# A change to a kernel

A Trainium2 kernel in raw Bass. Each change is traced through the code before it is run; then its result is given, and at the end why.

## The inputs

From the reference program:

~~~python
D_MODEL = 1024
BATCH = 1
SEQ = 512
DEPTH = 2
CHUNK = 64
Q_BLOCK = 128
EPS = 1e-6
NEG_INF = -1e30
MLA_HEADS = 8
QK_NOPE = 64
QK_ROPE = 32
V_HEAD = 64
Q_LORA = 256
KV_LORA = 128
ROPE_THETA = 10000.0
MLA_WIDTH = MLA_HEADS * V_HEAD
POOL_WINDOWS = (2, 4, 8, 16)
POOL_GROUPS = 4
POOL_GROUP_DIM = 64
POOL_WIDTH = POOL_GROUPS * POOL_GROUP_DIM
POOL_MAX_WIN = 16
SGU_BLOCK = 128
SGU_GROUPS = 4
SGU_GROUP_DIM = 64
SGU_WIDTH = SGU_GROUPS * SGU_GROUP_DIM
CONV_K = 3
CONV_WIDTH = 256
N_BRANCH = 4
D_FF = ((8 * D_MODEL + 3 * 256 - 1) // (3 * 256)) * 256
IN_SIZES = (Q_LORA, KV_LORA, QK_ROPE, POOL_WIDTH, SGU_WIDTH, SGU_WIDTH,
            CONV_WIDTH, CONV_WIDTH, CONV_WIDTH, N_BRANCH * D_MODEL)
IN_WIDTH = sum(IN_SIZES)
DEPTH_2 = 1
GRID_W = 64
CTX_LEN = 256
NA_HEADS = 8
NA_HEAD_DIM = 64
NA_WIN_ROWS = 8
NA_WIN_COLS = 16
GLA_HEADS = 4
GLA_DK = 64
GLA_DV = 128
GLA_GATE_RANK = 16
GLA_GATE_TAU = 16.0
GLA_LOG_ALPHA_MIN = -1.0
GLA_CHUNK = 64
N_MOD = 6
def setup_inputs(seed=0):
    out = dict(first_inputs(seed))
    for name, value in second_inputs(seed + 1).items():
        if name != "x":
            out[name + "_2"] = value
    return out
def setup_inputs(seed=0):
    import zlib
    import numpy as np
    out = dict(_drawn_inputs(seed))
    spreads = {}
    factors = {'g_cq': 7.263,
     'g_ckv': 4.575,
     'ctx_2': 5.787,
     'c_ctx_2': 3.493,
     'b_mod_2': 6.276,
     'norm1_g_2': 8.0,
     'norm2_g_2': 8.0,
     'na_q_norm_g_2': 8.0,
     'na_k_norm_g_2': 8.0,
     'na_rpb_2': 8.0,
     'gla_w_alpha_2': 6.223,
     'gla_b_alpha_2': 4.224,
     'gla_norm_g_2': 8.0,
     'w_branch_na_2': 2.981}
    for name, (base, spread) in spreads.items():
        noise = np.random.default_rng([zlib.crc32(name.encode()), seed]).standard_normal(out[name].shape)
        drawn = base * np.exp(spread * noise) if base else spread * noise
        out[name] = __import__('jax').numpy.asarray(drawn.astype(out[name].dtype))
    for name, factor in factors.items():
        out[name] = (out[name] * factor).astype(out[name].dtype)
    return out
~~~

## The kernel

This version passes the check below. Parts that the changes do not touch are left out, as marked.

~~~python
import numpy as np
import concourse.bass as bass
from concourse import mybir
from contextlib import ExitStack
F32 = mybir.dt.float32
F32R = mybir.dt.float32r
ALU = mybir.AluOpType
ACT = mybir.ActivationFunctionType
AXX = mybir.AxisListType.X
P, S, D, KT, TT = 128, 512, 1024, 8, 4
DEPTH, HEADS, FT, CTX = 2, 8, 22, 256
EPS = 1e-6
SCALE_MLA = (64 + 32) ** -0.5
BL = 140
B_CQ, B_KR, B_PIN, B_SU, B_SV, B_CVC, B_CVX, B_CVB = 0, (3, 5), (4, 6), 7, 9, 11, 13, 16
B_UQN, B_UQR, B_UKV, B_HEAD, B_BRA, B_OUT, B_FFN, B_DOWN = 15, 18, 19, 20, 52, 64, 72, 116
# ... lines 17 to 19 left out
USES = [("early", tuple(EARLY_BANK.count(b) for b in range(8))), ("head", (16, 16, 16, 4, 0, 0, 0, 0)),
        ("bra", (4, 4, 4, 4, 0, 0, 0, 0)), ("out", (2, 2, 2, 2, 0, 0, 0, 0)), ("ffn", (11, 11, 11, 11, 0, 0, 0, 0)),
        ("down", (2, 2, 2, 2, 0, 0, 0, 0))]
FIRST_USE, _t = {}, [0] * 8
for _name, _n in USES:
    FIRST_USE[_name] = tuple(_t)
    _t = [a + b for a, b in zip(_t, _n)]
# ... lines 27 to 33 stand in the diff
B2_NA, B2_BRA, B2_OUT, B2_FFN = B2 + N_EARLY, B2 + N_EARLY + 12, B2 + N_EARLY + 24, B2 + N_EARLY + 32
EARLY_2 = [(n, None) for n in ("lr_c", "kgc0", "zc0", "zc1", "zc2", "zc3")]
EARLY_2 += [("lr", 0), ("kg0", 1)] + [(n, None) for n in ("z0", "z1", "z2", "z3", "ks0")]
EARLY_2 += [("kg1", 2), ("kgc1", 2), ("ks1", None)]
EARLY_2 += [(f"vg{j}", 6) for j in range(6)]
# ... lines 39 to 47 left out
IN_TILES = [[(f"att{2 * p + h}_{d}", None) for d in range(2) for h in range(2)] for p in range(2)]
# ... lines 49 to 81 left out
C_IDENT, C_ONES, C_ROPE, C_INV, C_WIN, C_EPS, C_MASKQ, C_MASKK, N_CONST = 0, 128, 256, 768, 800, 802, 803, 931, 1059
class Count:
    def __init__(self, sem):
        self.sem, self.base, self.n, self.outer = sem, 0, 0, []
# ... lines 86 to 97 left out
def build(nc, io):
    NB = io["weights"].shape[0]
    ctx = ExitStack()
    with ctx:
# ... lines 102 to 110 left out
        resid = keep("resid", [P, KT, S])
        act_hi_at, act_lo_at = top[0], top[0] + KT * S * 4
        act_hi, act_lo = keep("act_hi", [P, KT, S], F32R), keep("act_lo", [P, KT, S], F32R)
        w_raw = keep("w_raw", [P, 2, 1024])
        w_hi, w_lo = keep("w_hi", [P, 2, 1024], F32R), keep("w_lo", [P, 2, 1024], F32R)
        tmp = keep("tmp", [P, 4, S])
        params_at = top[0]
        params = keep("params", [P, N_PARAM])
        const = keep("const", [P, N_CONST])
        spread = keep("spread", [P, 8, P])
        root, rroot = keep("root", [P, 8]), keep("rroot", [P, 8])
# ... lines 122 to 126 left out
        cs = keep("cs", [P, 2, 8])
        g_pre = keep("g_pre", [P, 8])
        pick = keep("pick", [P, 8])
# ... lines 130 to 154 left out
        early, _ = region(mix_end[0])
# ... lines 156 to 174 left out
        merge, _ = region(mrg_at)
        mrg_hi, mrg_lo = at("mrg_hi", [P, KT, S], phase + 16384, F32R), merge("mrg_lo", [P, KT, S], F32R)
        raw_hi, raw_lo = at("raw_hi", [P, KT, S], phase, F32R), at("raw_lo", [P, KT, S], phase + KT * S * 4, F32R)
# ... lines 178 to 181 left out
        mod_acc = at("mod_acc", [P, 32, P], act_lo_at)
        high, _ = region(rows_pos[0] + 2 * FT * S * 4)
# ... lines 184 to 188 left out
        y_root, y_rroot = spread[:, 0, :], spread[:, 1, :]
# ... lines 190 to 193 left out
        rstd_row, root_row = squares
# ... lines 195 to 216 left out
        bias = lay("bias", [P, 4, TT, 256], 40)
# ... lines 218 to 234 left out
        ident, ones = const[:, C_IDENT:C_IDENT + P], const[:, C_ONES:C_ONES + P]
        rope = const[:, C_ROPE:C_ROPE + S]
        inv16 = const[:, C_INV:C_INV + 32].rearrange("p (c t) -> p c t", c=2)
        eps = const[:, C_EPS:C_EPS + 1]
# ... lines 239 to 243 left out
        bank = [ctx.enter_context(nc.psum_tensor(f"bank{i}", [P, 512], F32)) for i in range(8)]
        square_acc = bank[5][:, :]
        def sem(name):
            return ctx.enter_context(nc.semaphore(name))
        const_loaded, params_loaded = sem("const_loaded"), sem("params_loaded")
        x_loaded = [sem(f"x_loaded{k}") for k in range(KT)]
        raw_loaded = [sem("raw_loaded0"), sem("raw_loaded1")]
        hi_split, blocks_split, blocks_done = sem("hi_split"), sem("blocks_split"), sem("blocks_done")
        bank_free = [sem(f"bank_free{b}") for b in range(8)]
        x_ready = sem("x_ready")
        y_sq, y_sum, root_done, spread_done, bc_done = (sem(n) for n in (
            "y_sq", "y_sum", "root_done", "spread_done", "bc_done"))
        x_sq, x_summed, x_root = sem("x_sq"), sem("x_summed"), sem("x_root")
# ... lines 257 to 263 stand in the diff
            k_rope_ready = (sem(n) for n in (
                "pooled_ready", "sv_root", "vn_ready", "conv_ready", "small_done", "sgu_ready", "br_hi_ready",
                "br_lo_ready", "q_rope_ready", "k_rope_ready"))
        staged, scored, negmax_ready, prob_ready, prob_turned, prob_t_ready, pv_done, acc_ready = (sem(n) for n in (
            "staged", "scored", "negmax_ready", "prob_ready", "prob_turned", "prob_t_ready", "pv_done", "acc_ready"))
# ... lines 269 to 274 left out
        cs_loaded, cs_ready, mod_used, mods_done, mod_ready = (sem(n) for n in (
            "cs_loaded", "cs_ready", "mod_used", "mods_done", "mod_ready"))
        mod_loaded = [sem(f"mod_loaded{j}") for j in range(4)]
        g_pre_loaded, ident_placed = sem("g_pre_loaded"), sem("ident_placed")
# ... lines 279 to 309 left out
        block = ctx.enter_context(nc.Block())
        @block.sync
        def _(sp):
            weights = io["weights"]
            mods = io["mods"]
# ... lines 315 to 324 stand in the diff
                    for j in range(4):
                        load(BL * l + B_DOWN + 4 * i + j, j % 2)
                        n = 24 * l + 4 * i + j
                        sp.wait_ge(mod_used, n + 3)
                        sp.dma_start(mod_raw[:, j % 2, :], mods[n]).then_inc(mod_loaded[j], 16)
            sp.dma_start(swap, io["swap"]).then_inc(swap_loaded, 16)
            with sp.Fori(B2 // 2, NB // 2) as i:
                for j in range(2):
                    load(2 * i + j, j)
            for b in range(NB // 2 * 2, NB):
                load(b, b % 2)
        @block.gpsimd
        def _(pool):
            def split(b, j):
                nc.gpsimd.tensor_tensor(w_hi[:, j, :], w_raw[:, j, :], one[:, 0:1].to_broadcast([P, 1024]), ALU.mult)\
                    .then_inc(hi_split, 1)
                pool.wait_ge(hi_split, b + 1)
                nc.gpsimd.tensor_tensor(w_lo[:, j, :], w_raw[:, j, :], w_hi[:, j, :].bitcast(F32),
# ... lines 343 to 352 stand in the diff
                        pool.wait_ge(raw_loaded[j], 16 * i + 16)
                        pool.wait_ge(blocks_done, 2 * i + j - 1)
                        split(2 * i + j, j)
            def add_scaled_rows(n):
                for k in range(KT):
                    pool.wait_ge(row_scaled, 8 * n + k + 1)
                    nc.gpsimd.tensor_tensor(resid[:, k, :], resid[:, k, :], tmp[:, k % 4, :], ALU.add)\
                        .then_inc(x_ready, 1)
# ... lines 361 to 366 left out
            for b in range(NB // 2 * 2, NB):
                pool.wait_ge(raw_loaded[b % 2], 16 * (b // 2 + 1))
                pool.wait_ge(blocks_done, b - 1)
                split(b, b % 2)
        @block.tensor
        def _(pe):
# ... lines 373 to 382 left out
            def take(b):
                pe.wait_ge(blocks_split, b + 3)
            def free(b, n):
                pe.wait_ge(bank_free[b], n + 1)
            def strip_sums(out, rows, start=True, stop=True):
                for g in range(TT):
                    last = mm(out[32 * g:32 * g + 32, :], ones[:, 0:32], rows[:, g * P:g * P + P], start=start, stop=stop)
                return last
            def strip_rows(out, strips):
                for g in range(TT):
                    last = mm(out[:, g * P:g * P + P], ident[:, 32 * g:32 * g + 1].to_broadcast([P, P]), strips,
                              start=True, stop=True)
                return last
# ... lines 396 to 398 left out
            def y_norm_last(n):
                pe.wait_ge(y_sq, 8 * n + 8)
                strip_sums(bank[7][:, 0:P], squares[1], start=False).then_inc(y_sum, 1)
# ... lines 402 to 404 left out
            def y_norm_spread(n):
                pe.wait_ge(spread_done, n + 1)
                strip_rows(bank[6], y_rroot).then_inc(bc_done, 1)
            def x_norm_sum(n, k):
                pe.wait_ge(x_sq, 8 * n + k + 1 - KT + len(SQUARED_BY_ACT))
                mm(bank[7][:, :], ones, squares[k % 2], start=(k == 0), stop=(k == KT - 1)).then_inc(x_summed, 1)
            def x_norm_added(n):
                pe.wait_ge(x_summed, 8 * n + KT - 1 + 2)
                strip_sums(bank[7][:, 0:P], sum_sq, stop=False)
            def x_norm_rest(n):
                pe.wait_ge(x_sq, 8 * n + len(SQUARED_BY_ACT))
                strip_sums(bank[7][:, 0:P], squares[(KT - 1) % 2], start=False).then_inc(x_summed, 1)
            def x_norm_total(n):
                pe.wait_ge(x_summed, 8 * n + KT - 1 + 2)
                mm(bank[7][:, :], ones, row_squares[:, KT - 2, :], start=True, stop=True).then_inc(x_summed, 1)
# ... lines 420 to 424 left out
            def high_parts(out, slot, tile, rows_hi, rows_lo, start):
                mm(out, w_hi[:, slot, tile * P:tile * P + P], rows_hi, start=start, stop=False)
                mm(out, w_hi[:, slot, tile * P:tile * P + P], rows_lo, start=False, stop=False)
            def low_part(out, slot, tile, rows_hi, stop):
                return mm(out, w_lo[:, slot, tile * P:tile * P + P], rows_hi, start=False, stop=stop)
            def block_product(b, out, slot, rows_hi, rows_lo, ks, start=True, stop=True, norm=None, each=None,
                              amid=None):
                pe.wait_ge(hi_split, b + 1)
                for t, k in enumerate(ks):
                    high_parts(out, slot, t, rows_hi[:, k, :], rows_lo[:, k, :], start and t == 0)
                    if each is not None:
                        each(k)
                if norm is not None:
                    y_norm_first(norm)
                if amid is not None:
                    amid()
                take(b)
                for t, k in enumerate(ks):
                    last = low_part(out, slot, t, rows_hi[:, k, :], stop and k == ks[-1])
# ... lines 444 to 460 stand in the diff
                    pe.wait_ge(hi_split, b + 1)
                    for k in range(KT):
                        mm(out, w_hi[:, slot, k * P:k * P + P], act_hi[:, k, :], start=(k == 0), stop=False)
                    for k in range(4):
                        mm(out, w_hi[:, slot, k * P:k * P + P], act_lo[:, k, :], start=False, stop=False)
                else:
                    for k in range(4, KT):
                        mm(out, w_hi[:, slot, k * P:k * P + P], act_lo[:, k, :], start=False, stop=False)
                    take(b)
                    for k in range(KT):
                        last = low_part(out, slot, k, act_hi[:, k, :], k == KT - 1)
                    last.then_inc(blocks_done, 1)
            def first_two(b, outs, lo0, slot, signal=True):
                take(b)
                take(b + 1)
# ... lines 476 to 491 left out
            def first_from_raw(b0, odd):
                for j in range(2):
                    b, slot, ks = b0 + j, (j + odd) % 2, range(KT - 1 if j == 0 else KT)
                    pe.wait_ge(hi_split, b + 1)
                    for k in ks:
                        pe.wait_ge(raw_lo_ready, 8 * DEPTH + k + 1)
                        high_parts(bank[j][:, :], slot, k, raw_hi[:, k, :], raw_lo[:, k, :], k == 0)
                        if j == 1 and k == 4:
                            pe.wait_ge(x_rroot, 1)
                            strip_rows(bank[7], y_rroot).then_inc(x_strips, 1)
# ... lines 502 to 505 left out
                    if j == 0:
                        x_norm_added(2 * DEPTH + 1)
                        x_norm_rest(2 * DEPTH + 1)
                        pe.wait_ge(raw_lo_ready, 8 * DEPTH + KT)
                        last = product(bank[j][:, :], slot, KT - 1, raw_hi[:, KT - 1, :], raw_lo[:, KT - 1, :], False, True)
                    last.then_inc(blocks_done, 1)
            def second_two(b0, lo0, odd):
                take(b0)
                for k in range(KT + 2):
# ... lines 515 to 519 left out
                    if k == 2:
                        pe.wait_ge(hi_split, b0 + 2)
# ... lines 522 to 576 left out
            def merging(l, b_bra, which, at, odd=0):
                at_hi, at_lo, _, _, _, _, heads_from = at
# ... lines 579 to 592 left out
            def w_out(l, b_out, which, at, odd=0, norm=None):
                _, _, _, _, m_hi, m_lo, _ = at
# ... lines 595 to 605 left out
            def take_bank(name):
                free(BANK_OF[name], USE_OF[name])
# ... lines 608 to 610 left out
            def mod_sums(half, b):
                for g in range(4):
                    last = mm(bank[b][32 * g:32 * g + 32, :], ones[:, 0:32],
                              mod_acc[:, 16 * half:16 * half + 16, 32 * g:32 * g + 32], start=True, stop=True)
                return last
            def context_sums(t):
                if t in (2, 4):
                    pe.wait_ge(ctx_squared, t // 2)
                    for j in range(4):
                        last = mm(bank[6][:, 0:CTX], ones, ctx_sq[:, j, :], start=(t == 2 and j == 0),
# ... lines 621 to 623 left out
                if k == 8:
                    pe.wait_ge(mod_used, 24 * (DEPTH - 1) + 16 + 4)
                    mod_sums(0, 5).then_inc(mods_first, 1)
            def context(out, slot, ks):
                for k in ks:
# ... lines 629 to 652 stand in the diff
                                  range(4 * half, 4 * half + 4), half == 0, half == 1)
                for u, b in ((4, B_PIN[0]), (5, B_PIN[1]), (6, B_SU), (7, B_SU + 1)):
                    if u < 6:
                        k_r(u - 4)
                    if u == 4 and l > 0:
                        pe.wait_ge(mod_ready, l)
                    if u == 6:
                        out = early_bank(u)
                        pe.wait_ge(hi_split, BL * l + b + 1)
# ... lines 662 to 664 left out
                        take(BL * l + b)
                        for k in range(KT):
                            last = low_part(out[:, :], b % 2, k, act_hi[:, k, :], k == KT - 1)
                        last.then_inc(blocks_done, 1)
                        pe.wait_ge(cq_sq, 3 * l + 3)
                    else:
                        full(BL * l + b, early_bank(u)[:, :], b % 2, (raw_hi, raw_lo) if u < 6 else (act_hi, act_lo))
                    if u == 6:
                        for k in range(2):
                            strip_sums(bank[7][:, 0:P], tmp[:, k, :], start=(k == 0), stop=(k == 1))
                        strip_sums(bank[7][:, P:2 * P], tmp[:, 2, :]).then_inc(cq_ss, 1)
                for half in range(2):
                    slot = (B_SV + half) % 2
                    pe.wait_ge(hi_split, BL * l + B_SV + half + 1)
# ... lines 679 to 1189 left out
        def _(act):
# ... lines 1191 to 1193 left out
            def rows_out(n, b0, per, then=None):
                run(root[:, 4:5], ones[:, 0:1], ACT.Sqrt)
                for t in range(KT):
# ... lines 1197 to 1199 left out
                    run(squares[m % 2], bank[m][:, :], ACT.Square).then_inc(y_sq, 1)
                    if t == KT - 1:
                        act.wait_ge(y_sum, 8 * n + 8 + 2)
                        run(y_root, bank[7][:, 0:P], ACT.Sqrt, bias=eps, scale=1.0 / D).then_inc(root_done, 1)
                    run(y[:, t, :], bank[m][:, :], ACT.Copy).then_inc(bank_free[m], 1)
                    if then is not None:
                        then(t)
            def context_norm(t):
                if t in (0, 2):
# ... lines 1209 to 1212 left out
                    run(ctx_sq[:, :, :], ctx_raw[:, 2 * t:2 * t + 4, :], ACT.Square).then_inc(ctx_squared, 1)
                if t == 4:
                    act.wait_ge(f_lo_ready, FT * DEPTH + 2)
                    act.wait_ge(ctx_ss, 2)
                    run(root_row_c, bank[6][:, 0:CTX], ACT.Sqrt, bias=eps, scale=1.0 / D).then_inc(ctx_root, 1)
                if t == 6:
                    act.wait_ge(blocks_done, BL * (DEPTH - 1) + B_DOWN + 3 * 7 + 1)
                    for k in range(KT):
                        act.wait_ge(ctx_t, k + 1)
                        run(hc_hi[:, k, :], ctx_raw[:, k, :], ACT.Identity, bias=mod(M_SHIFT1C, k)).then_inc(ctx_hi, 1)
            def x_squares(n, updated):
                for k in range(KT):
                    updated(k)
                    act.wait_ge(x_summed, 8 * n + k + 1)
                    run(squares[k % 2], resid[:, k, :], ACT.Square).then_inc(x_sq, 1)
            def x_norm(n):
                act.wait_ge(x_summed, 8 * n + 8 + 2)
                run(root_row, bank[7][:, :], ACT.Sqrt, bias=eps, scale=1.0 / D).then_inc(x_root, 1)
            def apply_hi(l):
                for k in range(KT):
                    act.wait_ge(t_ready, 8 * l + k + 1)
                    run(act_hi[:, k, :], bank[NORM_BANK[k % 2]][:, :], ACT.Copy).then_inc(hi_ready, 1)
            def ffn_one(b0, ordinal, f0, i, j):
                act.wait_ge(blocks_done, b0 + 4 * i + 2 * j + 1)
                run(tmp[:, j, :], bank[2 * j][:, :], ACT.Silu).then_inc(bank_free[2 * j], 1)
                act.wait_ge(bank_free[2 * j + 1], ordinal(2 * j + 1) + i + 2)
                run(f_hi[:, 2 * i + j, :], tmp[:, 2 + j, :], ACT.Copy).then_inc(f_hi_ready, 1)
            def ffn(b0, ordinal, f0):
                with act.Fori(1, FT // 2) as i:
                    for j in range(2):
                        ffn_one(b0, ordinal, f0, i, j)
            def ffn_scaled(b0, ordinal, f0):
                with act.Fori(0, FT // 2) as i:
                    for j in range(2):
                        act.wait_ge(bank_free[2 * j], ordinal(2 * j) + i + 2)
                        run(tmp[:, j, :], tmp[:, j, :], ACT.Silu).then_inc(silu_done, 1)
                        act.wait_ge(f_ready, f0 + 2 * i + j + 1)
                        run(f_hi[:, 2 * i + j, :], tmp[:, 2 + j, :], ACT.Copy).then_inc(f_hi_ready, 1)
            def merging(l, b_bra, which, at):
                at_hi, _, gates, _, m_hi, _, _ = at
                with act.Fori(0, 2) as i:
                    for pr in range(2):
# ... lines 1255 to 1257 left out
                            act.wait_ge(bank_free[2 + j], which("bra", 2 + j, 2 * i + pr, l) + 1)
                            run(gates[:, j, :], bank[j][:, :], ACT.Sigmoid).then_inc(bank_free[j], 1)
                        for j in range(2):
                            m = 4 * i + 2 * pr + j
                            act.wait_ge(mrg_ready, 8 * l + m + 1)
# ... lines 1263 to 1300 stand in the diff
                    run(tmp[:, u, :], cq_raw[:, u, :], ACT.Square).then_inc(cq_sq, 1)
                act.wait_ge(cq_ss, l + 1)
                run(cq_roots[:, 0, :], bank[7][:, 0:P], ACT.Sqrt, bias=eps, scale=1.0 / 256)
                run(cq_roots[:, 1, :], bank[7][:, P:2 * P], ACT.Sqrt, bias=eps, scale=1.0 / 128).then_inc(cq_root, 1)
                for u in (6, 7):
                    act.wait_ge(blocks_done, BL * l + B_SU + u - 5)
                    run(s_u[:, u - 6, :], bank[EARLY_BANK[u]][:, :], ACT.Copy).then_inc(bank_free[EARLY_BANK[u]], 1)
                act.wait_ge(blocks_done, BL * l + B_SV + 2)
                for tt in range(TT):
                    run(cv_b[:, tt // 2, tt % 2 * 256:tt % 2 * 256 + 256], bank[tt][:, 0:256], ACT.Square, accum_out=ss_v[:, tt:tt + 1])
                    run(s_v[:, tt, :], bank[tt][:, 0:256], ACT.Copy).then_inc(bank_free[tt], 1)
                for u in range(8, 12):
                    evacuated(u, l)
                run(root_v[:, :], ss_v[:, :], ACT.Sqrt, bias=eps, scale=1.0 / 256).then_inc(sv_root, 1)
                for j in range(3):
                    act.wait_ge(cqn_t, 3 * l + j + 1)
                    run(br_hi[:, j, :], cq_raw[:, j, :], ACT.Copy).then_inc(cqn_hi, 1)
                for u in (12, 13):
                    act.wait_ge(blocks_done, BL * l + B_CVC + u - 11)
                    run(cv_c[:, u % 2, :], bank[EARLY_BANK[u]][:, :], ACT.Copy).then_inc(bank_free[EARLY_BANK[u]], 1)
                act.wait_ge(blocks_done, BL * l + B_UQN + 1)
                for m in range(4):
                    u = 16 + m
                    run(q_nope[:, m, :], bank[EARLY_BANK[u]][:, :], ACT.Copy).then_inc(bank_free[EARLY_BANK[u]], 1)
                for u in (20, 21):
                    act.wait_ge(blocks_done, BL * l + B_CVB + u - 19)
                    run(cv_b[:, u % 2, :], bank[EARLY_BANK[u]][:, :], ACT.Copy).then_inc(bank_free[EARLY_BANK[u]], 1)
                for j in range(2):
                    act.wait_ge(conv_ready, 2 * l + j + 1)
                    run(br_hi[:, 4 + j, :], bank[6 + j][:, :], ACT.Copy).then_inc(br_hi_ready, 1)
                for m in range(4):
                    u = K_NOPE_USE[m]
                    act.wait_ge(k_nope_done, 4 * l + m + 1)
                    run(k_nope[:, m, :], bank[EARLY_BANK[u]][:, :], ACT.Copy).then_inc(bank_free[EARLY_BANK[u]], 1)
# ... lines 1335 to 1343 left out
                for c in range(2):
                    act.wait_ge(sgu_ready, 2 * l + c + 1)
                    run(br_hi[:, 2 + c, :], bank[EARLY_BANK[36 + c]][:, :], ACT.Copy).then_inc(br_hi_ready, 1)
                with act.Fori(0, HEADS // 2) as i:
                    for s in range(2):
# ... lines 1349 to 1358 left out
                        for qt in range(TT):
                            keys, at_p = (qt + 1) * P, qt * (qt + 1) // 2 * P
                            act.wait_ge(negmax_ready, 4 * h + qt + 1)
                            run(prob[:, at_p:at_p + keys], bank[4 + qt][:, 0:keys], ACT.Exp,
                                bias=negmax[:, qt:qt + 1], scale=SCALE_MLA,
# ... lines 1364 to 1367 left out
                        for kt, at_t in ((1, 512), (2, 896)):
                            act.wait_ge(prob_turned, 4 * h + kt + 1)
                            run(prob_t[:, s, at_t:at_t + (TT - kt) * P], bank[4 + kt][:, 0:(TT - kt) * P],
                                ACT.Copy).then_inc(prob_t_ready, 1)
                    act.wait_ge(pv_done, 4 * l + i + 1)
                    run(oa_hi[:, i, :], bank[3][:, :], ACT.Copy).then_inc(oa_hi_ready, 1)
                merging(l, BL * l + B_BRA, use, merge_1)
                rows_out(2 * l, BL * l + B_OUT, 1)
                for k in range(KT):
                    act.wait_ge(x_ready, 16 * l + 8 + k + 1)
                    if k >= 2:
                        act.wait_ge(lo_ready, 16 * l + 8 + k - 1)
                    run(bank[ROW_BANK[k % 2]][:, :], resid[:, k, :], ACT.Copy, scale=col(G_PRE_FFN, k))\
                        .then_inc(row_in_bank, 1)
                    act.wait_ge(row_in_bank, 16 * l + k + 1)
                    run(act_hi[:, k, :], bank[ROW_BANK[k % 2]][:, :], ACT.Copy).then_inc(hi_ready, 1)
                for k in range(KT):
                    run(row_squares[:, k, :], resid[:, k, :], ACT.Square).then_inc(x_sq, 1)
                x_norm(2 * l + 1)
# ... lines 1387 to 1392 stand in the diff
                if l < DEPTH - 1:
                    act.wait_ge(g_pre_loaded, 16 * (l + 1) + 16)
                    for k in range(KT):
                        act.wait_ge(x_ready, 16 * l + 16 + k + 1)
                        if k >= 2:
                            act.wait_ge(raw_lo_ready, 8 * (l + 1) + k - 1)
                        run(bank[BORDER_BANK[k % 2]][:, :], resid[:, k, :], ACT.Copy, scale=g_pre[:, k:k + 1])\
                            .then_inc(row_in_bank, 1)
                        act.wait_ge(row_in_bank, 16 * l + 8 + k + 1)
                        run(raw_hi[:, k, :], bank[BORDER_BANK[k % 2]][:, :], ACT.Copy).then_inc(raw_hi_ready, 1)
                    for k in range(KT):
                        run(row_squares[:, k, :], resid[:, k, :], ACT.Square).then_inc(x_sq, 1)
                else:
                    def context_out(k):
# ... lines 1407 to 1412 left out
                        act.wait_ge(x_ready, 16 * l + 16 + k + 1)
# ... lines 1414 to 1418 left out
            def apply_hi_mod(n, shift, src=lambda k: tmp[:, k % 4, :]):
                for k in range(KT):
                    act.wait_ge(t_ready, 8 * (DEPTH + n) + k + 1)
                    run(act_hi[:, k, :], src(k), ACT.Identity, bias=mod(shift, k)).then_inc(hi_ready, 1)
# ... lines 1423 to 1436 left out
            run(la[:, :, :], la[:, :, :], ACT.Ln, bias=ones[:, 0:1]).then_inc(ln_ready, 1)
# ... lines 1438 to 1441 left out
            for m in range(4):
# ... lines 1443 to 1451 left out
                run(grid(k_na[:, m, 0:S]), raster, ACT.Copy, scale=sec(S_NAK)).then_inc(bank_free[BANK_OF[f"kn{m}"]], 1)
# ... lines 1453 to 1457 left out
            def values_turned(m):
                ready(act, f"vtc{m}")
                run(v_na[:, 0:4, m * P:m * P + P], bank[BANK_OF[f"vt{m}"]][:, :].rearrange("p (t d) -> p t d", t=4),
                    ACT.Copy).then_inc(bank_free[BANK_OF[f"vt{m}"]], 1)
                run(v_na[:, 4:6, m * P:m * P + P],
                    bank[BANK_OF[f"vtc{m}"]][:, 0:CTX].rearrange("p (t d) -> p t d", t=2),
                    ACT.Copy).then_inc(bank_free[BANK_OF[f"vtc{m}"]], 1)
            for m in range(4):
# ... lines 1466 to 1468 left out
                run(grid(v_feat[:, m % 2, 0:S]), bank[BANK_OF[f"vn{m}"]][:, :].rearrange("p (r g c) -> p r g c", r=8, g=8),
                    ACT.Copy).then_inc(bank_free[BANK_OF[f"vn{m}"]], 1)
# ... lines 1471 to 1476 left out
            for j, c in enumerate((0, 2, 1, 3)):
                start, end = (cum, la) if c < 2 else (la, cum)
                act.wait_ge(exps_ready, j + 1)
                run(k_inv[:, c, :], start[:, c, 0:S], ACT.Exp, scale=-1.0).then_inc(exp_step, 1)
# ... lines 1481 to 1536 left out
            def na_exp(n):
                for s in range(2):
                    j = 2 * (n % 2) + s
                    act.wait_ge(na_negmax, 2 * n + s + 1)
                    run(na_prob[:, n % 2, s, :], bank[4 + 2 * (n % 2) + s][:, :], ACT.Exp, bias=negmax[:, j:j + 1],
                        scale=q_scale[:, 2 * (n // 4) + s, n % 4:n % 4 + 1],
# ... lines 1543 to 1599 left out
        def _(dve):
# ... lines 1601 to 1603 left out
            def did(ins):
                step.inc(ins)
                dve.wait_ge(step.sem, step.value())
# ... lines 1607 to 1626 left out
            def x_norm(n):
                dve.wait_ge(step.sem, x_norm_later(n))
# ... lines 1629 to 1654 left out
            def raw_low(l, k):
                dve.wait_ge(raw_hi_ready, 8 * l + k + 1)
                v.scalar_tensor_tensor(raw_lo[:, k, :], resid[:, k, :], g_pre[:, k:k + 1], raw_hi[:, k, :].bitcast(F32),
                                       ALU.mult, ALU.subtract).then_inc(raw_lo_ready, 1)
            def add_rows(gains, x0, then=None):
                def scaled(k):
                    if k >= 4:
                        dve.wait_ge(x_ready, x0 + k - 3)
# ... lines 1663 to 1666 left out
                for k in range(KT):
                    following = scaled(k + 1) if k < KT - 1 and then is None else None
                    dve.wait_ge(step.sem, there)
                    v.tensor_tensor(resid[:, k, :], resid[:, k, :], tmp[:, k % 4, :], ALU.add).then_inc(x_ready, 1)
# ... lines 1671 to 1674 left out
            def ffn_scaled(rstd_there, b0, ordinal, f0):
                with dve.Fori(0, FT // 2) as i:
                    for j in range(2):
# ... lines 1678 to 1689 left out
                        v.tensor_tensor(f_lo[:, 2 * i + j, :], tmp[:, 2 + j, :], f_hi[:, 2 * i + j, :].bitcast(F32),
                                        ALU.subtract).then_inc(f_lo_ready, 1)
            def ffn_one(b0, ordinal, f0, i, j):
# ... lines 1693 to 1698 left out
                v.tensor_tensor(f_lo[:, 2 * i + j, :], tmp[:, 2 + j, :], f_hi[:, 2 * i + j, :].bitcast(F32),
                                ALU.subtract).then_inc(f_lo_ready, 1)
# ... lines 1701 to 1704 left out
            def merging(l, b_bra, which, at):
                at_hi, at_lo, gates, sums, m_hi, m_lo, _ = at
                with dve.Fori(0, 2) as i:
                    step.enter(i, 4)
                    for pr in range(2):
# ... lines 1710 to 1721 left out
                        for j in range(2):
                            m = 4 * i + 2 * pr + j
                            dve.wait_ge(mrg_hi_ready, 8 * l + m + 1)
                            v.tensor_tensor(m_lo[:, m, :], bank[2 + j][:, :], m_hi[:, m, :].bitcast(F32),
                                            ALU.subtract).then_inc(bank_free[2 + j], 1)
# ... lines 1727 to 1765 left out
                                           bank[6][:, CTX:2 * CTX], ALU.mult, ALU.mult).then_inc(ctx_t, 1)
            def context_low():
                for k in range(KT):
                    if k == 6:
                        dve.wait_ge(blocks_done, BL * (DEPTH - 1) + B_DOWN + 3 * 7 + 2)
# ... lines 1771 to 1778 stand in the diff
            for j in range(4):
                v.memset(credit[:, 28 + j:29 + j], 0.0).then_inc(mod_used, 1)
            for j in range(2):
                v.memset(credit[:, 16 + j:17 + j], 0.0).then_inc(y_sum, 1)
                v.memset(credit[:, 18 + j:19 + j], 0.0).then_inc(x_summed, 1)
# ... lines 1784 to 1808 stand in the diff
                    dve.wait_ge(bank_free[EARLY_BANK[u]], use("early", EARLY_BANK[u], EARLY_NTH[u], l) + 2)
                dve.wait_ge(x_bc, l + 1)
                apply(l)
                dve.wait_ge(blocks_done, BL * l + B_PIN[0] + 1)
                v.tensor_tensor(pin[:, 0, 16:], bank[EARLY_BANK[4]][:, :], rstd_row, ALU.mult)\
# ... lines 1814 to 1819 left out
                did(v.tensor_tensor(bank[3][0:96, :], bank[3][0:96, :], rstd_row[0:96, :], ALU.mult))
                v.tensor_tensor(rope_scr[0:32, 0, :], bank[3][0:32, :], rope[0:32, :], ALU.mult)
                v.tensor_tensor(rope_scr[0:32, 1, :], bank[3][64:96, :], rope[64:96, :], ALU.mult)\
                    .then_inc(bank_free[3], 1)
                dve.wait_ge(blocks_done, BL * l + B_PIN[1] + 1)
                v.tensor_tensor(pin[:, 1, 16:], bank[EARLY_BANK[5]][:, :], rstd_row, ALU.mult)\
# ... lines 1826 to 1837 left out
                v.reciprocal(cq_rroots, cq_roots).then_inc(cq_spread, 1)
# ... lines 1839 to 1907 left out
                for j in range(2):
                    dve.wait_ge(br_hi_ready, 6 * l + 1 + j)
                    v.tensor_tensor(br_lo[:, 4 + j, :], bank[6 + j][:, :], br_hi[:, 4 + j, :].bitcast(F32),
                                    ALU.subtract).then_inc(br_lo_ready, 1)
                stage_qk(0, (1,))
                for c in range(2):
                    dve.wait_ge(br_hi_ready, 6 * l + 3 + c)
                    b = EARLY_BANK[34 + c]
                    v.scalar_tensor_tensor(br_lo[:, c, :], bank[b][:, :], col(POOL_SCALE, c), br_hi[:, c, :].bitcast(F32),
                                           ALU.mult, ALU.subtract).then_inc(br_lo_ready, 1)
# ... lines 1918 to 1926 left out
                for c in range(2):
                    dve.wait_ge(br_hi_ready, 6 * l + 5 + c)
                    b = EARLY_BANK[36 + c]
                    v.tensor_tensor(br_lo[:, 2 + c, :], bank[b][:, :], br_hi[:, 2 + c, :].bitcast(F32),
                                    ALU.subtract).then_inc(br_lo_ready, 1)
# ... lines 1932 to 1994 left out
                def rows_low(k):
                    dve.wait_ge(hi_ready, 8 * (2 * l + 1) + k + 1)
                    v.tensor_tensor(act_lo[:, k, :], bank[ROW_BANK[k % 2]][:, :], act_hi[:, k, :].bitcast(F32),
                                    ALU.subtract).then_inc(lo_ready, 1)
                for k in range(KT):
                    if k >= 4:
                        dve.wait_ge(x_ready, 16 * l + 8 + k - 3)
# ... lines 2002 to 2005 left out
                for k in (KT - 2, KT - 1):
                    rows_low(k)
                squares_total(2 * l + 1, bank[6][:, :])
                rstd_there = x_norm_later(2 * l + 1)
# ... lines 2010 to 2015 stand in the diff
                        dve.wait_ge(ctx_root, 1)
                        v.reciprocal(bank[6][:, CTX:2 * CTX], root_row_c).then_inc(ctx_rstd, 1)
                    if l == DEPTH - 1 and t == 6:
                        context_scaled()
# ... lines 2020 to 2027 left out
                if l < DEPTH - 1:
                    dve.wait_ge(g_pre_loaded, 16 * (l + 1) + 16)
                    def row_low(k):
                        dve.wait_ge(raw_hi_ready, 8 * (l + 1) + k + 1)
                        v.tensor_tensor(raw_lo[:, k, :], bank[BORDER_BANK[k % 2]][:, :], raw_hi[:, k, :].bitcast(F32),
                                        ALU.subtract).then_inc(raw_lo_ready, 1)
                    for k in range(KT):
                        if k >= 4:
                            dve.wait_ge(x_ready, 16 * l + 16 + k - 3)
# ... lines 2037 to 2056 left out
            dve.wait_ge(x_ready, 16 * DEPTH + 8)
            def apply_mod(a, gain, shift):
                def low(k):
# ... lines 2060 to 2062 left out
                    v.scalar_tensor_tensor(act_lo[:, k, :], tmp[:, k % 4, :], mod(shift, k),
                                           act_hi[:, k, :].bitcast(F32), ALU.add, ALU.subtract).then_inc(lo_ready, 1)
# ... lines 2065 to 2121 left out
            for j in range(2):
                read_out(dve, f"kss{j}")
                v.reciprocal(k_rroots[:, 384 * j:384 * j + 384], k_roots[:, 384 * j:384 * j + 384]).then_inc(k_spread, 1)
# ... lines 2125 to 2219 left out
            def na_rows(n):
                p, b = divmod(n, 4)
                for s in range(2):
                    j, scores = 2 * (n % 2) + s, bank[4 + 2 * (n % 2) + s]
                    slot = 2 * (p % 2) + s
                    scale, unscale = (t[:, 2 * p + s, b:b + 1] for t in (q_scale, q_unscale))
# ... lines 2226 to 2483 left out
def kernel(**inputs):
# ... lines 2485 to 2503 left out
    io = {k: nc.dram_tensor(k, v.shape, F32, kind="ExternalInput").ap() for k, v in arrays.items()}
    io["out"] = nc.dram_tensor("out", (KT, P, S), F32, kind="ExternalOutput").ap()
# ... lines 2506 to 2508 left out
~~~

## The check

Each version is built for the chip and then run in the instruction-level simulator with its race detector on. The run must end, and the outputs must be finite and agree with the reference within bounds. A version can fail by a data race, a semaphore race, a deadlock, NaN or inf, wrong values, a read of memory that it has not written, or a refusal by the build. The simulator fills memory that was never written with NaN and refuses most reads of bytes that still belong to an earlier tile.

## Change 1, to the kernel above

~~~diff
--- before.py
+++ after.py
@@ -27,7 +27,7 @@
 BANK_USES = tuple(_t)
 ROW_BANK, BORDER_BANK = (4, 7), (7, 3)
 NORM_BANK = (5, 7)
-SQUARED_BY_ACT = (0, 2, 4, 6, 7)
+SQUARED_BY_ACT = tuple(range(KT))
 Q_ROPE_USE, K_NOPE_USE = (22, 23, 24, 28), (25, 26, 27, 29)
 B2 = DEPTH * BL
 N_EARLY = 25
@@ -257,7 +257,7 @@
         t_ready, hi_ready, lo_ready = sem("t_ready"), sem("hi_ready"), sem("lo_ready")
         raw_hi_ready, raw_lo_ready, x_rstd, x_bc, x_sq_odd, cq_sq = (sem(n) for n in (
             "raw_hi_ready", "raw_lo_ready", "x_rstd", "x_bc", "x_sq_odd", "cq_sq"))
-        x_in_bank = sem("x_in_bank")
+        warm_ready, first_rroot = sem("warm_ready"), sem("first_rroot")
         cq_ss, cq_root, cq_spread, cq_bc, cqn_t, cqn_hi, cqn_lo = (sem(n) for n in (
             "cq_ss", "cq_root", "cq_spread", "cq_bc", "cqn_t", "cqn_hi", "cqn_lo"))
         pooled_ready, sv_root, vn_ready, conv_ready, small_done, sgu_ready, br_hi_ready, br_lo_ready, q_rope_ready, \
@@ -315,10 +315,12 @@
             def load(b, j):
                 sp.wait_ge(blocks_split, b + 1)
                 sp.dma_start(w_raw[:, j, :], weights[b]).then_inc(raw_loaded[j], 16)
+            load(0, 0)
             for k in range(KT):
                 sp.dma_start(resid[:, k, :], io["x"][k]).then_inc(x_loaded[k], 16)
-            with sp.Fori(0, DEPTH) as l:
-                with sp.Fori(0, B_DOWN // 2) as i:
+            load(1, 1)
+            for l in range(DEPTH):
+                with sp.Fori(0 if l else 1, B_DOWN // 2) as i:
                     for j in range(2):
                         load(BL * l + 2 * i + j, j)
                 with sp.Fori(0, (BL - B_DOWN) // 4) as i:
@@ -343,10 +345,6 @@
                                         ALU.subtract).then_inc(blocks_split, 1)
             nc.gpsimd.memset(one[:, 0:1], 1.0).then_inc(blocks_split, 1)
             nc.gpsimd.memset(one[:, 1:2], 1.0).then_inc(blocks_split, 1)
-            pool.wait_ge(blocks_split, 2)
-            for j in range(2):
-                pool.wait_ge(raw_loaded[j], 16)
-                split(j, j)
             def split_pairs(first, end):
                 with pool.Fori(first, end) as i:
                     for j in range(2):
@@ -444,17 +442,18 @@
                 last.then_inc(blocks_done, 1)
             def full(b, out, slot, rows=(act_hi, act_lo), amid=None):
                 block_product(b, out, slot, rows[0], rows[1], range(KT), amid=amid)
-            def full_first(b, out, slot):
+            def first_behind_rows(b, out, slot):
                 pe.wait_ge(hi_split, b + 1)
-                for k in range(KT):
-                    pe.wait_ge(raw_hi_ready, k + 1)
-                    mm(out, w_hi[:, slot, k * P:k * P + P], raw_hi[:, k, :], start=(k == 0), stop=False)
-                take(b)
-                for k in range(KT):
-                    low_part(out, slot, k, raw_hi[:, k, :], False)
-                for k in range(KT):
-                    pe.wait_ge(raw_lo_ready, k + 1)
-                    last = mm(out, w_hi[:, slot, k * P:k * P + P], raw_lo[:, k, :], start=False, stop=(k == KT - 1))
+                for k in range(KT + 1):
+                    if k < KT:
+                        pe.wait_ge(raw_hi_ready, k + 1)
+                        mm(out, w_hi[:, slot, k * P:k * P + P], raw_hi[:, k, :], start=(k == 0), stop=False)
+                        if k == 0:
+                            take(b)
+                        low_part(out, slot, k, raw_hi[:, k, :], False)
+                    if k > 0:
+                        pe.wait_ge(raw_lo_ready, k)
+                        last = mm(out, w_hi[:, slot, k * P - P:k * P], raw_lo[:, k - 1, :], start=False, stop=(k == KT))
                 last.then_inc(blocks_done, 1)
             def half_full(b, out, slot, half):
                 if half == 0:
@@ -629,24 +628,31 @@
                     pe.wait_ge(ctx_lo, k + 1)
                     last = product(out[:, 0:CTX], slot, k, hc_hi[:, k, :], hc_lo[:, k, :], k == 0, k == KT - 1)
                 return last
+            pe.wait_ge(warm_ready, 1)
+            for _ in range(4):
+                mm(bank[7][:, :], mod_acc[:, 0, :], mod_acc[:, 0:4, :], start=True, stop=True)
+            free(0, 0)
+            first_behind_rows(B_CQ, bank[0][:, :], B_CQ % 2)
             pe.wait_ge(const_loaded, 16)
-            mm(bank[7][:, :], ones, rope, start=True, stop=True)
-            for k in range(KT):
-                if k in SQUARED_BY_ACT:
-                    pe.wait_ge(x_sq, SQUARED_BY_ACT.index(k) + 1)
-                else:
-                    pe.wait_ge(x_sq_odd, k // 2 + 1)
-                mm(bank[7][:, :], ones, tmp[:, k % 4, :], start=(k == 0), stop=(k == KT - 1)).then_inc(x_summed, 1)
-            free(0, 0)
-            full_first(B_CQ, bank[0][:, :], B_CQ % 2)
+            def first_square(k):
+                pe.wait_ge(x_sq, k + 1)
+                strip_sums(bank[7][:, 0:P], tmp[:, k % 4, :], k == 0, k == KT - 1).then_inc(x_summed, 1)
+            def first_squares():
+                for k in range(4, KT):
+                    first_square(k)
             free(1, 0)
-            full(B_CQ + 1, bank[1][:, :], (B_CQ + 1) % 2, (raw_hi, raw_lo))
+            block_product(B_CQ + 1, bank[1][:, :], (B_CQ + 1) % 2, raw_hi, raw_lo, range(KT),
+                          each=lambda k: first_square(k - 4) if k >= 4 else None, amid=first_squares)
+            def first_broadcast(k):
+                if k == 4:
+                    pe.wait_ge(first_rroot, 1)
+                    strip_rows(bank[6], y_rroot).then_inc(x_bc, 1)
             for l in range(DEPTH):
                 def early_bank(u):
                     free(EARLY_BANK[u], use("early", EARLY_BANK[u], EARLY_NTH[u], l))
                     return bank[EARLY_BANK[u]]
-                full(BL * l + B_CQ + 2, early_bank(2)[:, :], (B_CQ + 2) % 2, (raw_hi, raw_lo),
-                     (lambda: x_norm_total(2 * l)) if l > 0 else None)
+                block_product(BL * l + B_CQ + 2, early_bank(2)[:, :], (B_CQ + 2) % 2, raw_hi, raw_lo, range(KT),
+                              each=None if l else first_broadcast, amid=(lambda: x_norm_total(2 * l)) if l else None)
                 kr_out = early_bank(3)
                 def k_r(half):
                     block_product(BL * l + B_KR[half], kr_out[:, :], B_KR[half] % 2, raw_hi, raw_lo,
@@ -1263,38 +1269,41 @@
                             run(m_hi[:, m, :], bank[2 + j][:, :], ACT.Copy).then_inc(mrg_hi_ready, 1)
             def out_of(name, dst, func=ACT.Copy, cols=S, part=slice(0, P), at_col=0, **kw):
                 run(dst, bank[BANK_OF[name]][part, at_col:at_col + cols], func, **kw).then_inc(bank_free[BANK_OF[name]], 1)
-            act.dma_start(const[:, :], io["const"]).then_inc(const_loaded, 16)
             act.dma_start(g_pre[:, :], io["g_pre"][0]).then_inc(g_pre_loaded, 16)
             act.dma_start(cs[:, :, :], io["cs"]).then_inc(cs_loaded, 16)
-            act.wait_ge(const_loaded, 16)
-            run(root[:, 5:6], ones[:, 0:1], ACT.Silu)
             def raw_high(l, k):
                 run(raw_hi[:, k, :], resid[:, k, :], ACT.Copy, scale=g_pre[:, k:k + 1]).then_inc(raw_hi_ready, 1)
             act.wait_ge(g_pre_loaded, 16)
+            def weights_high(b):
+                act.wait_ge(raw_loaded[b], 16)
+                run(w_hi[:, b, :], w_raw[:, b, :], ACT.Copy).then_inc(hi_split, 1)
+            weights_high(0)
             for k in range(KT):
-                act.wait_ge(x_ready, k + 1)
-                if k in SQUARED_BY_ACT:
-                    if k >= 4:
-                        act.wait_ge(x_summed, k - 4 + 1 + 2)
-                    run(tmp[:, k % 4, :], resid[:, k, :], ACT.Square).then_inc(x_sq, 1)
-                if k < 4:
-                    raw_high(0, k)
-                elif k > 4:
-                    run(bank[k - 3][:, :], resid[:, k - 1, :], ACT.Copy, scale=g_pre[:, k - 1:k]).then_inc(x_in_bank, 1)
-                    act.wait_ge(x_in_bank, k - 4)
-                    run(raw_hi[:, k - 1, :], bank[k - 3][:, :], ACT.Copy).then_inc(raw_hi_ready, 1)
-            run(bank[5][:, :], resid[:, KT - 1, :], ACT.Copy, scale=g_pre[:, KT - 1:KT]).then_inc(x_in_bank, 1)
-            act.wait_ge(x_in_bank, 4)
-            run(raw_hi[:, KT - 1, :], bank[5][:, :], ACT.Copy).then_inc(raw_hi_ready, 1)
-            act.wait_ge(cs_loaded, 16)
-            run(cs[:, :, :], cs[:, :, :], ACT.Silu).then_inc(cs_ready, 1)
+                act.wait_ge(x_loaded[k], 16)
+                raw_high(0, k)
+                if k == 4:
+                    act.dma_start(const[:, :], io["const"]).then_inc(const_loaded, 16)
+            weights_high(1)
+            for k in range(KT):
+                if k >= 4:
+                    act.wait_ge(x_summed, k - 4 + 1 + 2)
+                run(tmp[:, k % 4, :], resid[:, k, :], ACT.Square).then_inc(x_sq, 1)
+            act.wait_ge(const_loaded, 16)
             run(root[:, 5:6], ones[:, 0:1], ACT.Sqrt)
             for l in range(DEPTH):
-                x_norm(2 * l)
+                if l > 0:
+                    x_norm(2 * l)
+                else:
+                    act.wait_ge(x_summed, 8 + 2)
+                    run(y_root, bank[7][:, 0:P], ACT.Sqrt, bias=eps, scale=1.0 / D).then_inc(x_root, 1)
                 act.wait_ge(x_ready, 16 * l + 8)
                 act.dma_start(params[:, :], io["params"][l]).then_inc(params_loaded, 16)
-                act.wait_ge(x_rstd, l + 1)
-                run(bank[6][:, :], rstd_row, ACT.Copy).then_inc(x_bc, 1)
+                if l > 0:
+                    act.wait_ge(x_rstd, l + 1)
+                    run(bank[6][:, :], rstd_row, ACT.Copy).then_inc(x_bc, 1)
+                else:
+                    act.wait_ge(x_bc, 1)
+                    run(rstd_row, bank[6][:, :], ACT.Copy).then_inc(x_rstd, 1)
                 apply_hi(l)
                 for u in range(3):
                     act.wait_ge(bank_free[u], use("early", u, 0, l) + 2)
@@ -1387,6 +1396,9 @@
                 if l == DEPTH - 1:
                     act.dma_start(ctx_raw[:, :, :], io["ctx"]).then_inc(ctx_loaded, 16)
                     act.dma_start(second[:, :], io["second"]).then_inc(second_loaded, 16)
+                if l == 0:
+                    act.wait_ge(cs_loaded, 16)
+                    run(cs[:, :, :], cs[:, :, :], ACT.Silu).then_inc(cs_ready, 1)
                 ffn_scaled(BL * l + B_FFN, lambda b: use("ffn", b, 0, l), FT * l)
                 act.dma_start(g_pre[:, :], io["g_pre"][l + 1]).then_inc(g_pre_loaded, 16)
                 rows_out(2 * l + 1, BL * l + B_DOWN, 3, context_norm if l == DEPTH - 1 else None)
@@ -1771,8 +1783,7 @@
                     dve.wait_ge(ctx_hi, k + 1)
                     v.scalar_tensor_tensor(hc_lo[:, k, :], ctx_raw[:, k, :], mod(M_SHIFT1C, k),
                                            hc_hi[:, k, :].bitcast(F32), ALU.add, ALU.subtract).then_inc(ctx_lo, 1)
-            did(v.memset(pick[:, :], 0.0))
-            did(v.memset(pick[:, 3:4], 1.0))
+            v.memset(mod_acc[:, 0:4, :], 1.0).then_inc(warm_ready, 1)
             for b in range(8):
                 v.memset(credit[:, b:b + 1], 0.0).then_inc(bank_free[b], 1)
             v.memset(mx[:, :], 0.0).then_inc(acc_ready, 1)
@@ -1784,25 +1795,23 @@
             for j in range(2):
                 v.memset(negmax[:, j:j + 1], 0.0).then_inc(f_lo_ready, 1)
                 v.memset(rinv[:, j:j + 1], 0.0).then_inc(mrg_lo_ready, 1)
+            def weights_low(b):
+                dve.wait_ge(hi_split, b + 1)
+                v.tensor_tensor(w_lo[:, b, :], w_raw[:, b, :], w_hi[:, b, :].bitcast(F32), ALU.subtract)\
+                    .then_inc(blocks_split, 1)
+            weights_low(0)
+            dve.wait_ge(g_pre_loaded, 16)
             for k in range(KT):
                 dve.wait_ge(x_loaded[k], 16)
                 v.memset(credit[:, 20 + k:21 + k], 0.0).then_inc(x_ready, 1)
-                if k not in SQUARED_BY_ACT:
-                    if k >= 4:
-                        dve.wait_ge(x_summed, k - 4 + 1 + 2)
-                    v.tensor_tensor(tmp[:, k % 4, :], resid[:, k, :], resid[:, k, :], ALU.mult).then_inc(x_sq_odd, 1)
-                    if k == 3:
-                        dve.wait_ge(g_pre_loaded, 16)
-                    if k >= 3:
-                        for j in (k - 3, k - 2):
-                            raw_low(0, j)
-            for k in range(4, KT):
-                dve.wait_ge(raw_hi_ready, k + 1)
-                v.tensor_tensor(raw_lo[:, k, :], bank[k - 2][:, :], raw_hi[:, k, :].bitcast(F32), ALU.subtract)\
-                    .then_inc(raw_lo_ready, 1)
+                raw_low(0, k)
+            weights_low(1)
             for l in range(DEPTH):
                 dve.wait_ge(x_root, 2 * l + 1)
-                v.reciprocal(rstd_row, root_row).then_inc(x_rstd, 1)
+                if l > 0:
+                    v.reciprocal(rstd_row, root_row).then_inc(x_rstd, 1)
+                else:
+                    v.reciprocal(y_rroot, y_root).then_inc(first_rroot, 1)
                 dve.wait_ge(x_rstd, l + 1)
                 latent(l, 0)
                 def evacuated(u):
@@ -2010,6 +2019,8 @@
                 ffn_scaled(rstd_there, BL * l + B_FFN, lambda b: use("ffn", b, 0, l), FT * l)
                 dve.wait_ge(f_lo_ready, FT * l + FT + 2)
                 def beside(t):
+                    if l == 0 and t == 0:
+                        dve.wait_ge(cs_ready, 1)
                     if l < DEPTH - 1 or t < KT - 1:
                         modulation(l, range(3 * t, 3 * t + 3))
                     if l == DEPTH - 1 and t == 5:
~~~

### Trace

1. The hunks in order.
 - `SQUARED_BY_ACT` grows from 5 to 8 entries, which feeds the `x_sq` counts.
 - `x_in_bank` goes; `warm_ready` and `first_rroot` come.
 - SP: `load(0, 0)` goes ahead of the x loads and `load(1, 1)` behind them; the layer loop is unrolled and starts at pair 1 in layer 0.
 - Pool: its splits of blocks 0 and 1 are removed, with `wait_ge(blocks_split, 2)` and the two `raw_loaded` waits.
 - PE: `full_first` becomes `first_behind_rows`; warm-up matmuls read `mod_acc` into bank 7; square sums become strips in bank 7; the first broadcast goes into bank 6.
 - ACT: `weights_high(0/1)` write `w_hi` and add to `hi_split`; squares go through `tmp`; the const DMA and the `cs` Silu move.
 - DVE: `pick` memsets go; a `mod_acc` memset and `weights_low(0/1)` come, the latter adding to `blocks_split`; `raw_low` runs for all k; a reciprocal into `y_rroot`; a `cs_ready` wait in `beside`.

2. `x_sq` counts. Norm 0 now adds 8. `x_norm_sum` waits for `8 * n + k + 1 - KT + 8` = 8n+k+1; `x_norm_rest` waits for 8n+8. For n=1, k=0 that is 9, the first square of norm 1. Consistent. The old figures were three lower, matching five squares.

3. `x_summed` in norm 0. DVE credits give 2, and `first_square(0..7)` gives 8, total 10. ACT at k=4 waits for 3, which is square 0 consumed, so `tmp[:, 0]` may be reused; at k=7 it waits for 6. `wait_ge(x_summed, 8 + 2)` then covers all strips. ACT no longer waits for `x_ready` before squaring: can PE add before DVE's credits? PE first passes `take(0)` and `raw_lo_ready`, and the latter comes from DVE after the credits. Closed.

4. Warm-up. `v.memset(mod_acc[:, 0:4, :], 1.0)` precedes `warm_ready`; the lhsT is [128,128] and the rhs is 4×128 = 512 columns, one bank. `mod_acc` lies on `act_lo`. DVE first rewrites that in `apply(0)`, after `x_bc` 1, which PE raises after the warm-up. Bank 7 is next written by PE itself with start at square 0. Closed.

5. Norm 0 chain. PE strips feed ACT's `y_root` (`x_root` 1), DVE's `y_rroot` (`first_rroot` 1), PE's `strip_rows(bank[6], ...)` at k=4 of block 2 (`x_bc` 1), ACT's `rstd_row` (`x_rstd` 1), then DVE's wait. No instruction waits on a later one of its own queue. `ones` and `ident` are behind PE's `const_loaded` wait, and `eps` behind ACT's. DVE passes `x_rstd` only after ACT has read bank 6, so those two do not meet there. Each strip lies in its own quadrant, so by the Trainium skill's PSUM page its start clears only that quadrant's bits. Closed.

6. `cs`: the Silu waits for `cs_loaded` and precedes `ffn_scaled`; `beside(0)` waits for `cs_ready` 1. The printed lines show no reader of `pick`; other lines are left out.

7. Start of `blocks_split`. Pool's two memsets (m1, m2) give 2. SP's `load(0, 0)` needs only 1. From it follow `raw_loaded[0]`, `weights_high(0)`, `hi_split` 1 and `weights_low(0)` (w0), which adds to `blocks_split` from DVE. Is w0 ordered after m2? `load(0, 0)` proves only m1. So `load(1, 1)`, waiting for 2, can be met by {m1, m2} or by {m1, w0}. In time m2 is a one-column memset and w0 sits behind a DMA, so the value comes out right; the order is nevertheless not established. Formerly Pool alone added to this semaphore.

8. `hi_split` at the handover to Pool. After the two removed splits, the remaining splits begin at block 2; the call of `split_pairs` is left out, but `2 * i + j` with pair 1 follows from the removed preamble. Pool for b=2 waits for `raw_loaded[0]` 32 and `blocks_done` 1, then `split(2, 0)` raises `hi_split`. ACT raises it for block 1 in `weights_high(1)`, after `raw_high(0, 7)` and `raw_loaded[1]` 16. Does anything put `weights_high(1)` before Pool's increment?
 - `raw_loaded[0]` 32 comes from `load(2, 0)`, which SP issues once `blocks_split` is 3, that is after {m1, m2, w0}. SP issued `load(1, 1)` earlier, but its landing does not show that ACT has run its copy.
 - `blocks_done` 1 is PE's block 0: `raw_hi_ready` 8, `raw_lo_ready` 8, `take(0)`. `raw_hi_ready` 8 is raised by `raw_high(0, 7)`, the instruction before `weights_high(1)`; `raw_lo_ready` 8 by DVE before `weights_low(1)`.
 Neither path contains `weights_high(1)`.

9. Consequence. Values: `hi_split` is 1 after ACT's block 0. The next increment is ACT's (block 1) or Pool's (block 2), unordered. Two waits want 2: PE's `block_product(B_CQ + 1, ...)`, `pe.wait_ge(hi_split, b + 1)` with b=1, and DVE's `weights_low(1)`, `dve.wait_ge(hi_split, b + 1)`. If ACT's copy of weight block 1 runs late, Pool's increment meets both, and `w_hi[:, 1, :]` is read before ACT wrote it. Does `weights_low(1)` or PE hold a second wait on `raw_loaded[1]`? `weights_low` has only the `hi_split` wait, and `block_product` has only that one ahead of its first high parts; neither waits on `raw_loaded[1]`. The suspicion stands.

10. The same on `blocks_split`. Pool's low part of block 2 waits for `hi_split` 3, which is ACT 0, ACT 1 and Pool 2, but not w1. So 4 can be {m1, m2, w0, w1} or {m1, m2, w0, Pool's block 2}. PE's `take(1)` waits for 4, and so does SP's `load(3, 1)`, which overwrites `w_raw[:, 1, :]` that `weights_low(1)` reads. On a bad order that is a data race on `w_raw`, but it too stems from the semaphore with two unordered incrementers.

11. In likely timing, ACT's block 1 copy follows `raw_high(0, 7)` at once, while Pool must wait for PE's last `raw_lo` product and then run its own 1024-column split. The values would then come out right and no hang arises: SP needs 3 for block 2 and gets w0; Pool needs `blocks_done` 1 and PE gives it. Only the ordering is missing.

12. Weighing. The norm counts, banks, operands and startup waits close. The open places that the trace found are `hi_split` at 2 (step 8), `blocks_split` at 4 (step 10) and `blocks_split` at 2 (step 7): each is a wait that increments from two unordered engines can meet. The one at `load(1, 1)` is earliest in the program. A race detector working on order rather than arrival should report a semaphore race before any data are wrong; the data race on `w_raw` ranks behind, as its consequence. What remains in favour of a pass is that the run's actual timing is benign.

Verdict before the run: it fails with a semaphore race (chance of passing: 24 in 100).

### Result

The version failed with a semaphore race.

~~~text
SemaphoreRace: DVE (I-10548) increments semaphore 113:blocks_split from 2 to 3 and is not ordered after SP (I-177)'s wait for it >= 2, which can be met by Pool (I-421) (incremented it to 2) and also by this update: on hardware the wait may pass after either.
~~~

## Trying a fix

Step 7 found it: Pool (I-421) is m2, DVE (I-10548) is w0 raising `blocks_split` from 2 to 3, SP (I-177) the `load(1, 1)` wait. DVE needs an edge from m2; Pool needs one from w1, for steps 8 and 10.

~~~diff
--- before.py
+++ after.py
@@ -346,4 +346,5 @@
             nc.gpsimd.memset(one[:, 0:1], 1.0).then_inc(blocks_split, 1)
             nc.gpsimd.memset(one[:, 1:2], 1.0).then_inc(blocks_split, 1)
+            pool.wait_ge(blocks_split, 4)
             def split_pairs(first, end):
                 with pool.Fori(first, end) as i:
@@ -1797,4 +1798,5 @@
                 v.memset(rinv[:, j:j + 1], 0.0).then_inc(mrg_lo_ready, 1)
             def weights_low(b):
+                dve.wait_ge(blocks_split, b + 2)
                 dve.wait_ge(hi_split, b + 1)
                 v.tensor_tensor(w_lo[:, b, :], w_raw[:, b, :], w_hi[:, b, :].bitcast(F32), ALU.subtract)\
~~~

`weights_low(0)` now follows both memsets, the increments SP counted. Pool's wait for 4 counts m1, m2, w0 and w1; w1 follows ACT's second `hi_split` increment, so Pool's first increments of both semaphores come later. No cycle appears: blocks 0 and 1 need nothing further from Pool. The remaining risk is a hidden second fault in lines left out, such as a reader of `pick` or an unseen wait on a semaphore whose incrementer changed. Chance of passing: 73 in 100.

The patched version passed the check.

The run confirms that both added waits together pass, though not on a chip. Neither was tested alone. The forecast's "Pool's first increments of both semaphores come later" is false of `blocks_split`: Pool's memsets come before its wait; only its splits come later. That wait gives up the overlap of Pool's block 2 split with `weights_low(1)`. By the code, waiting for 2 ahead of `load(0, 0)` would also mend step 7 (not run).

## Why change 1 failed

For a wait for at least a count, an increment that the wait did not count, and that could meet it in place of one that it counted, must be ordered after that wait, or after the increments that it counted. The path to `weights_low(0)` starts from a load that needs only the first memset, so it gave neither. Before the change Pool alone incremented this semaphore, so its own order covered the wait.

On a chip the reported pair harms nothing: whichever increment satisfies the wait, the load fills an unused slot, and the memset writes `one`. Only the checker objects there; the unreported `hi_split` handover could do harm (not run).

The trace in hindsight. The verdict was right, and step 7 decided it. One statement in step 8 is too strong: `blocks_split` at 3 need not be {m1, m2, w0}, since the gap of step 7 also allows {m1, w0, w1}, and step 12's list of open places omits that wait. The conclusion of step 8 stands, because {m1, m2, w0} remains possible. Step 4 rested on the left-out `apply`, and step 8 on the left-out call of `split_pairs`, which it said.

The failing run settles only step 7. The second fault, of steps 8 to 10 (`hi_split` at 2, `blocks_split` at 4), was not reported. By the code the patched version lacks it: `pool.wait_ge(blocks_split, 4)` can be met only by two memsets and two `weights_low` increments, and the second of those follows `weights_high(1)`.

To carry over. When part of a counting semaphore's increments moves from one engine to another, take each wait for at least a count on it and check that every increment it does not count, and that could meet it in place of one that it counts, is ordered after the wait or after the increments that it counts.
